# Startup rework: PE-side depthwise conv for two channel chunks, reordered weight staging and stores, new conv interleave

A Trainium2 kernel in raw Bass for eight cores, reviewed for correctness before it was run.

## The reference

~~~python
import jax, jax.numpy as jnp
from jax import lax
import numpy as np
D_MODEL = 1024
BATCH = 16
SEQ = 4096
DEPTH = 1
DEC_BATCH = 32
DEC_SEQ = 64
PAST_LEN = 4096
CHUNK = 64
D_MIX = D_MODEL
D_A = D_MIX // 2
D_B = D_MIX - D_A
D_IN = 2 * D_A + 3 * D_B
CONV_A_WIDTH = 31
CONV_B_WIDTH = 3
D_FF = -(-8 * D_MODEL // (3 * 256)) * 256
EPS = 1e-6
kernel_name = "hybrid_conformer_shortconv_stream_step"
def rms_norm(x, g):
    x32 = x.astype(jnp.float32)
    y = x32 * lax.rsqrt(jnp.mean(x32 * x32, axis=-1, keepdims=True) + EPS)
    return (y * g.astype(jnp.float32)).astype(x.dtype)
def layer_norm(x, g, b):
    x32 = x.astype(jnp.float32)
    mu = jnp.mean(x32, axis=-1, keepdims=True)
    xc = x32 - mu
    y = xc * lax.rsqrt(jnp.mean(xc * xc, axis=-1, keepdims=True) + EPS)
    return (y * g.astype(jnp.float32) + b.astype(jnp.float32)).astype(x.dtype)
def causal_dwconv(u, hist, w):
    k = w.shape[0]
    up = jnp.concatenate([hist.astype(u.dtype), u], axis=1)
    y = lax.conv_general_dilated(
        up, w[:, None, :].astype(u.dtype), window_strides=(1,), padding="VALID",
        dimension_numbers=("NWC", "WIO", "NWC"), feature_group_count=u.shape[-1])
    return y, up[:, up.shape[1] - (k - 1):, :]
def mixer(h, hist_a, hist_b, w_in, conv_a_w, conv_a_b, ln_g, ln_b, conv_b_w, w_out):
    p = jnp.einsum("btd,de->bte", h, w_in)
    a_val, a_gate, g_b, g_c, v = jnp.split(
        p, [D_A, 2 * D_A, 2 * D_A + D_B, 2 * D_A + 2 * D_B], axis=-1)
    a = a_val * jax.nn.sigmoid(a_gate)
    a, new_a = causal_dwconv(a, hist_a, conv_a_w)
    a = jax.nn.silu(layer_norm(a + conv_a_b, ln_g, ln_b))
    u, new_b = causal_dwconv(g_c * v, hist_b, conv_b_w)
    bo = g_b * u
    out = jnp.einsum("bte,ed->btd", jnp.concatenate([a, bo], axis=-1), w_out)
    return out, new_a, new_b
def swiglu(h, w_gate_up, w_down):
    gu = jnp.einsum("btd,df->btf", h, w_gate_up)
    g, u = jnp.split(gu, 2, axis=-1)
    return jnp.einsum("btf,fd->btd", jax.nn.silu(g) * u, w_down)
def setup_inputs(seed: int = 0) -> dict:
    key = jax.random.key(seed)
    ks = jax.random.split(key, 20)
    n = jax.random.normal
    f32 = jnp.float32
    return {
        "x_prompt": n(ks[0], (BATCH, SEQ, D_MODEL), f32),
        "x_sample": n(ks[1], (DEC_BATCH, DEC_SEQ, D_MODEL), f32),
        "cache_conv_a": 0.5 * n(ks[2], (DEPTH, DEC_BATCH, CONV_A_WIDTH - 1, D_A), f32),
        "cache_conv_b": 0.5 * n(ks[3], (DEPTH, DEC_BATCH, CONV_B_WIDTH - 1, D_B), f32),
        "norm_mix_pre": 1.0 + 0.01 * n(ks[4], (DEPTH, D_MODEL), f32),
        "norm_mix_post": 1.0 + 0.01 * n(ks[5], (DEPTH, D_MODEL), f32),
        "w_in": n(ks[6], (DEPTH, D_MODEL, D_IN), f32) * D_MODEL ** -0.5,
        "conv_a_w": n(ks[7], (DEPTH, CONV_A_WIDTH, D_A), f32) * CONV_A_WIDTH ** -0.5,
        "conv_a_b": 0.01 * n(ks[8], (DEPTH, D_A), f32),
        "conv_a_ln_g": 1.0 + 0.01 * n(ks[9], (DEPTH, D_A), f32),
        "conv_a_ln_b": 0.01 * n(ks[10], (DEPTH, D_A), f32),
        "conv_b_w": n(ks[11], (DEPTH, CONV_B_WIDTH, D_B), f32) * CONV_B_WIDTH ** -0.5,
        "w_out": n(ks[12], (DEPTH, D_MIX, D_MODEL), f32) * D_MIX ** -0.5,
        "norm_ffn_pre": 1.0 + 0.01 * n(ks[13], (DEPTH, D_MODEL), f32),
        "norm_ffn_post": 1.0 + 0.01 * n(ks[14], (DEPTH, D_MODEL), f32),
        "w_gate_up": n(ks[15], (DEPTH, D_MODEL, 2 * D_FF), f32) * D_MODEL ** -0.5,
        "w_down": n(ks[16], (DEPTH, D_FF, D_MODEL), f32) * D_FF ** -0.5,
    }
def reference(x_prompt, x_sample, cache_conv_a, cache_conv_b, norm_mix_pre, norm_mix_post,
              w_in, conv_a_w, conv_a_b, conv_a_ln_g, conv_a_ln_b, conv_b_w, w_out,
              norm_ffn_pre, norm_ffn_post, w_gate_up, w_down):
    def run(x, hists_a, hists_b):
        new_as, new_bs = [], []
        for l in range(DEPTH):
            m, na, nb = mixer(rms_norm(x, norm_mix_pre[l]), hists_a[l], hists_b[l],
                              w_in[l], conv_a_w[l], conv_a_b[l], conv_a_ln_g[l],
                              conv_a_ln_b[l], conv_b_w[l], w_out[l])
            x = x + rms_norm(m, norm_mix_post[l])
            f = swiglu(rms_norm(x, norm_ffn_pre[l]), w_gate_up[l], w_down[l])
            x = x + rms_norm(f, norm_ffn_post[l])
            new_as.append(na)
            new_bs.append(nb)
        return x, jnp.stack(new_as), jnp.stack(new_bs)
    nb_p = x_prompt.shape[0]
    zeros_a = jnp.zeros((DEPTH, nb_p, CONV_A_WIDTH - 1, D_A), x_prompt.dtype)
    zeros_b = jnp.zeros((DEPTH, nb_p, CONV_B_WIDTH - 1, D_B), x_prompt.dtype)
    y_prompt, conv_a_prompt, conv_b_prompt = run(x_prompt, zeros_a, zeros_b)
    y_sample, conv_a_sample, conv_b_sample = run(x_sample, cache_conv_a, cache_conv_b)
    return (y_prompt, y_sample, conv_a_prompt, conv_b_prompt, conv_a_sample, conv_b_sample)
~~~

## The kernel before

This version passed the check below.

Parts that the change does not touch are left out, as marked.

~~~python
import numpy as np
import concourse.bass as bass
import concourse.mybir as mybir
from concourse.bass_utils import run_bass_kernel_spmd
F32 = mybir.dt.float32
BF16 = mybir.dt.bfloat16
AF = mybir.ActivationFunctionType
ALU = mybir.AluOpType
D = 1024
DA = 512
DB = 512
DIN = 2560
DFF = 2816
KA = 31
KB = 3
EPS = 1e-6
NDC = 8
NFC = 22
NPAR = 37
RING = 8
NTMP = 9
N_CORES = 8
E_ORDER = [0, 4, 1, 5, 2, 6, 3, 7, 12, 16, 8, 13, 17, 9, 14, 18, 10, 15, 19, 11]
class _Op:
    __slots__ = ("eng", "fn", "deps", "idx", "signal", "dma_slot", "dma_val", "waits", "sigval")
class Prog:
    ENGS = ("pe", "act", "dve", "pool", "sp")
# ... lines 28 to 115 left out
class _Psum:
    def __init__(self):
        self.held = [False] * 8
        self.stamp = [0] * 8
        self.clock = 0
    def alloc1(self):
        free = [b for b in range(8) if not self.held[b]]
        assert free, "out of PSUM banks"
        b = min(free, key=lambda k: self.stamp[k])
        self.held[b] = True
        return b
    def alloc_pair(self):
        free = [b for b in range(0, 8, 2) if not self.held[b] and not self.held[b + 1]]
        assert free, "out of PSUM bank pairs"
        b = min(free, key=lambda k: max(self.stamp[k], self.stamp[k + 1]))
        self.held[b] = self.held[b + 1] = True
        return b
    def release(self, *banks):
        for b in banks:
            assert self.held[b]
# ... lines 136 to 138 left out
def build_program(NP, SEQ, NS, LS=64):
    assert SEQ % 512 == 0 and (NS * LS) % 128 == 0 and NS * (KA - 1) <= 128
    nc = bass.Bass("TRN2", target_bir_lowering=False)
    P = Prog()
    PS = _Psum()
    def din(name, shape, dt=F32):
        return nc.dram_tensor(name, list(shape), dt, kind="ExternalInput").ap()
    def dout(name, shape, dt=F32):
        return nc.dram_tensor(name, list(shape), dt, kind="ExternalOutput").ap()
# ... lines 148 to 171 left out
    ws_in = nc.dram_tensor("ws_in", [10, 128, 2048], BF16, kind="Internal").ap()
    ws_gu = nc.dram_tensor("ws_gu", [NFC, 128, 2048], BF16, kind="Internal").ap()
    ws_dn = nc.dram_tensor("ws_dn", [12, 128, 2048], BF16, kind="Internal").ap()
    from contextlib import ExitStack
    es = ExitStack()
    def sb(name, shape, dt=F32):
        return es.enter_context(nc.sbuf_tensor(name, list(shape), dt))
# ... lines 179 to 203 left out
    ps = es.enter_context(nc.psum_tensor("ps", [128, 4096], F32))
# ... lines 205 to 208 left out
    def new_tmp(pin=False):
        while True:
            i = cnt["tmp"] % NTMP
            cnt["tmp"] += 1
            if i not in tmp_pinned:
                break
        if pin:
            tmp_pinned.add(i)
        return tmp_t[i], ("tmp", i)
    def new_st():
# ... lines 219 to 230 left out
    def stage(which):
        kind, k = which
        if kind == "act":
            ap = actT[:, 8 * k:8 * k + 8, :].rearrange("p j t -> p (j t)").bitcast(F32)
            return ap, [("actT", j) for j in range(8 * k, 8 * k + 8)]
        if kind == "h":
            return h_t[:, 2 * k:2 * k + 2, :].rearrange("p t d -> p (t d)"), [("h", 2 * k), ("h", 2 * k + 1)]
        if kind == "xnT":
            return xnT[:].rearrange("p c t -> p (c t)").bitcast(F32), [("xnT", t) for t in range(4)]
        if kind == "xn":
            return xn_all[:].rearrange("p t d -> p (t d)").bitcast(F32), [("xn", t) for t in range(4)]
        bf, k = k // 2, k % 2
        return (x_t[bf][:, 2 * k:2 * k + 2, :].rearrange("p t d -> p (t d)"),
                [("x", bf, 2 * k), ("x", bf, 2 * k + 1)])
    ST_IN = [("act", 0), ("act", 1), ("h", 0), ("h", 1)]
    ncnv = {"in": 0, "gu": 0}
    late_stores = []
    pending = []
    gpool = {"ap": [("act", 0), ("act", 1)], "pos": 0}
    def set_pool(ap):
        gpool["ap"] = ap
        gpool["pos"] = 0
    def pool_of(kind, b):
        x = [("x", 2 * b.buf), ("x", 2 * b.buf + 1)]
        return {"pre": [("act", 0), ("act", 1)], "mid": x + [("act", 0)], "D": x + [("xnT", 0), ("xn", 0)]}[kind]
    stored = set()
    def cast_stage(rs):
        for item in list(pending):
            if rs is None or any(r in rs for r in item[0]):
                pending.remove(item)
                item[1]()
    def convert(kind, idx, slot, keep, pos):
        dst, dst_r = ring[slot], ("ring", slot)
        n = ncnv[kind]
        ncnv[kind] += 1
        if kind == "in":
            where = ST_IN[n % len(ST_IN)]
        else:
            where = gpool["ap"][gpool["pos"] % len(gpool["ap"])]
            gpool["pos"] += 1
        sap, srs = stage(where)
        src = w_in_v if kind == "in" else w_gu_v
        col = IN_COLS[idx] if kind == "in" else (idx % 2) * DFF + (idx // 2) * 256
        goff = 0 if kind == "in" else NDC
        cast_stage(srs)
        while len(late_stores) >= 3:
            late_stores.pop(0)[1]()
        P.op("sp", lambda e: e.dma_start(out=sap.rearrange("p (dc e) -> p dc e", dc=NDC), in_=src[:, :, col:col + 256]),
             writes=srs, dma_slot=("stg",) + where)
        if kind == "in":
            split = ["dve"] if idx < 4 else ["act"]
        else:
            split = ["act", "act", "act", "pool"] if len(gpool["ap"]) == 4 else ["act"]
        outs = [("ringp", slot, dc) for dc in range(NDC)]
        ws = ws_in if kind == "in" else ws_gu
        w = ("ws", kind, idx)
        def store():
            P.op("sp", lambda e: e.dma_start(out=ws[idx], in_=dst[:, :]),
                 reads=[dst_r] + outs, writes=[w], dma_slot=("wst", slot))
        def cast():
            free_slot(slot)
            for dc in range(NDC):
                en = split[dc % len(split)]
                sv, dv = sap[:, dc * 256:(dc + 1) * 256], dst[:, dc * 256:(dc + 1) * 256]
                g = gT[:, goff + dc:goff + dc + 1]
                wr = [outs[dc]] + ([dst_r] if dc == 0 else [])
                if en == "act":
                    P.op("act", lambda e, sv=sv, dv=dv, g=g: e.activation(out=dv, in_=sv, func=AF.Copy, scale=g),
                         reads=srs + ["gT"], writes=wr)
                else:
                    P.op(en, lambda e, sv=sv, dv=dv, g=g: e.tensor_scalar(out=dv, in0=sv, scalar1=g, scalar2=None, op0=ALU.mult),
                         reads=srs + ["gT"], writes=wr)
            if keep:
                late_stores.append((slot, store))
                stored.add((kind, idx))
        if kind == "in" and idx < 4:
            cast()
        else:
            pending.append((srs, cast, slot, pos))
        return outs
    def free_slot(slot):
        while any(v[0] == slot for v in late_stores):
            late_stores.pop(0)[1]()
    def flush_stores():
        while late_stores:
            late_stores.pop(0)[1]()
    class Ring:
        def __init__(self, seq):
            self.seq = seq
            self.pos = 0
            self.used = 0
            self.next = 0
            self.extra = {}
            self.turn = {}
        def emit(self):
# ... lines 326 to 334 left out
            else:
# ... lines 336 to 343 left out
                self.extra[n] = parts
        def fill(self):
            while self.pos < min(self.used + RING, len(self.seq), self.limit):
                self.emit()
# ... lines 348 to 353 left out
        lag = None
        def get(self, kind, idx):
            n = self.next
            assert self.seq[n] == (kind, idx), (self.seq[n], kind, idx)
# ... lines 358 to 364 left out
            return ring[slot], [("ring", slot)] + self.extra[n]
        def done(self, k):
            self.used += k
            self.fill()
    IN_COLS = [0, 512, 256, 768, 1536, 2048, 1024, 1792, 2304, 1280]
    P.op("sp", lambda e: e.dma_start(out=ident_f[:], in_=ident_in[:, :]), writes=["ident_f"], dma_slot="c0")
    pstage, pstage_r = new_tmp()
    P.op("sp", lambda e: e.dma_start(out=pstage[0:KA, :], in_=conv_a_w[:, :]), writes=[pstage_r], dma_slot="c2")
    P.op("sp", lambda e: e.dma_start(out=pstage[31:32, :], in_=conv_a_b[:, :]), writes=["ps1"], dma_slot="c3")
    P.op("sp", lambda e: e.dma_start(out=pstage[32:33, :], in_=ln_g[:, :]), writes=["ps2"], dma_slot="c4")
# ... lines 375 to 377 left out
    for k, g in enumerate((g_pre1, g_pre2)):
        P.op("sp", lambda e, k=k, g=g: e.dma_start(out=gstage[k * NDC:(k + 1) * NDC, 0:128],
                                                   in_=g[0, :].rearrange("(dc p) -> dc p", p=128)),
             writes=[("gs", k)] + ([gstage_r] if k == 0 else []), dma_slot=("c7", k))
    P.op("dve", lambda e: e.tensor_copy(out=ident_b[:], in_=ident_f[:]), reads=["ident_f"], writes=["ident_b"])
    P.op("dve", lambda e: e.memset(ones_f[:], 1.0 / DA), writes=["ones_f"])
    P.op("dve", lambda e: e.memset(neghalf[:], -0.5), writes=["neghalf"])
    P.op("dve", lambda e: e.memset(eps_t[:], EPS), writes=["eps_t"])
    def load_gb():
        for i, g in enumerate((g_post1, g_post2)):
            P.op("act", lambda e, i=i, g=g: e.dma_start(out=gb_t[i][:], in_=g[0, :].partition_broadcast(128)),
                 writes=[("gb", i)], dma_slot=("c1", i))
    tb = PS.alloc1()
    def _ptr(e):
        ins = None
        for c in range(4):
            ins = e.transpose(out=bank(tb)[:, c * 64:c * 64 + NPAR], in_=pstage[0:NPAR, c * 128:(c + 1) * 128],
                              identity=ident_f[0:NPAR, 0:NPAR])
        ins = e.transpose(out=bank(tb)[:, 256:272], in_=gstage[0:16, 0:128], identity=ident_f[0:16, 0:16])
        return ins
    P.op("pe", _ptr, reads=[pstage_r, "ps1", "ps2", "ps3", "ps4", "ident_f", gstage_r, ("gs", 0), ("gs", 1)], writes=[("ps", tb)])
    P.op("dve", lambda e: e.tensor_copy(out=gT[:], in_=bank(tb)[:, 256:272]), reads=[("ps", tb)], writes=["gT"])
    P.op("dve", lambda e: e.tensor_copy(out=pT[:], in_=bank(tb)[:, 0:256].rearrange("p (c k) -> p c k", k=64)[:, 0:4, 0:NPAR]),
         reads=[("ps", tb)], writes=["pT"])
    P.op("dve", lambda e: e.tensor_scalar(out=pT[:, :, 0:KA], in0=pT[:, :, 0:KA], scalar1=0.5, scalar2=None, op0=ALU.mult),
         reads=["pT"], writes=["pT"])
    PS.release(tb)
    def prep_out_dn(after):
        for q in range(2):
            P.op("pool", lambda e, q=q: e.dma_start(out=wo_sb[:, 4 * q:4 * q + 4, :], in_=w_out_v[:, 4 * q:4 * q + 4, :]),
                 reads=after, writes=[("wo", q)], dma_slot=("prep_out", q))
        for half in range(2):
            for q in range(6):
                nfc = 4 if q < 5 else 2
                P.op("pool", lambda e, half=half, q=q, nfc=nfc: e.dma_start(
                    out=ws_dn_v[half * 6 + q, :, 0:nfc, :], in_=w_dn_v[:, 4 * q:4 * q + nfc, half * 512:(half + 1) * 512]),
                    writes=[("ws", "dn", half * 6 + q)], dma_slot=("prep_dn", half * 6 + q))
    def rstd(ss, ss_r, n=1, en="pool"):
        r, r_r = new_st4()
        if en == "act":
            P.op("act", lambda e: e.activation(out=r[:, 0:n], in_=ss[:, 0:n], func=AF.Ln, bias=eps_t[:, 0:1]),
                 reads=[ss_r, "eps_t"], writes=[r_r])
            P.op("act", lambda e: e.activation(out=r[:, 0:n], in_=r[:, 0:n], func=AF.Exp, scale=-0.5), reads=[r_r], writes=[r_r])
            return r, r_r
        t, t_r = new_st4()
        P.op("pool", lambda e: e.tensor_scalar(out=t[:, 0:n], in0=ss[:, 0:n], scalar1=EPS, scalar2=None, op0=ALU.add),
             reads=[ss_r], writes=[t_r])
        P.op("pool", lambda e: e.tensor_tensor(out=r[:, 0:n], in0=t[:, 0:n], in1=neghalf[:, 0:1].broadcast_to([128, n]), op=ALU.pow),
             reads=[t_r, "neghalf"], writes=[r_r])
        return r, r_r
    def norm_tr(xn, xn_r, dstT, dst_name, tt):
        b = PS.alloc1()
        pb = bank(b).bitcast(BF16)
        def _tr(e):
# ... lines 432 to 434 left out
            return ins
        P.op("pe", _tr, reads=[xn_r, "ident_b"], writes=[("ps", b)])
        P.op("act", lambda e: e.activation(out=dstT[:, :, tt * 128:(tt + 1) * 128],
                                           in_=pb.rearrange("p (c t) -> p c t", t=128), func=AF.Copy),
             reads=[("ps", b)], writes=[(dst_name, tt)])
        PS.release(b)
    def dma_tr(xn, xn_r, dstT, dst_name, tt):
        P.op("sp", lambda e: e.dma_start_transpose(out=dstT[:, :, tt * 128:(tt + 1) * 128], in_=xn),
# ... lines 443 to 445 left out
    def make_blocks():
        blks = []
        for s in range(NP):
            nb = SEQ // 512
            for k in range(nb):
                b = Blk()
                b.kind = "p"
                b.nseg, b.L, b.TT = 1, 512, 4
                b.first, b.last = (k == 0), (k == nb - 1)
                b.seqs = [s]
                b.xrows = [x_p[s, k * 512 + t * 128:k * 512 + (t + 1) * 128, :] for t in range(4)]
# ... lines 457 to 484 left out
    nblk = len(blocks)
    def aview(buf, c, b, lo, n, hist):
        w = hist + b.L
        v = buf[:, c, 0:b.nseg * w].rearrange("p (s l) -> p s l", s=b.nseg)
# ... lines 489 to 554 left out
    def win_mm(b, piece, q):
        N = b.TT * 128
        bk = PS.alloc1()
        slot, srs = piece
        wv = slot.rearrange("p (dc e) -> p dc e", dc=NDC)
        def _mm(e):
            ins = None
            for dc in range(NDC):
# ... lines 563 to 567 left out
    def p1_chunk(b, c, pv, pg, aux=None):
        N = b.TT * 128
# ... lines 570 to 582 left out
    def phaseA1p1(b):
        for c in range(4):
# ... lines 585 to 589 left out
            yield
    def p2_get(g):
        return W.get("in", 4 + 3 * g), W.get("in", 5 + 3 * g), W.get("in", 6 + 3 * g)
    def p2_chunk(b, c, pieces, mid=None):
        N = b.TT * 128
# ... lines 595 to 597 left out
        bgc = win_mm(b, pc, q)
        if mid is not None:
            mid(c)
        bgb = win_mm(b, pg, q)
        vs, vs_r = new_tmp()
        P.op("act", lambda e: e.activation(out=vs[:, 0:N], in_=bank(bvv, N), func=AF.Copy),
             reads=[("ps", bvv)], writes=[vs_r])
        P.op("dve", lambda e: e.tensor_tensor(
            out=aview(cv_ext, c, b, KB - 1, b.L, KB - 1), in0=nview(bank(bgc, N), b), in1=nview(vs[:, 0:N], b), op=ALU.mult),
            reads=[("ps", bgc), vs_r], writes=[("bbody", c)])
        u, u_r = new_tmp()
        P.op("dve", lambda e: e.tensor_scalar(
            out=nview(u[:, 0:N], b), in0=aview(cv_ext, c, b, 0, b.L, KB - 1), scalar1=pT[:, c, 34:35], scalar2=None, op0=ALU.mult),
            reads=[("bbody", c), ("bhist", c), "pT"], writes=[u_r])
        for k in range(1, KB):
            P.op("dve", lambda e, k=k: e.scalar_tensor_tensor(
                out=nview(u[:, 0:N], b), in0=aview(cv_ext, c, b, k, b.L, KB - 1), scalar=pT[:, c, 34 + k:35 + k],
                in1=nview(u[:, 0:N], b), op0=ALU.mult, op1=ALU.add),
                reads=[("bbody", c), ("bhist", c), "pT", u_r], writes=[u_r])
        mh, mh_r = b.mh[c]
        P.op("dve", lambda e: e.tensor_tensor(out=mh[:, 0:N], in0=bank(bgb, N), in1=u[:, 0:N], op=ALU.mult),
             reads=[("ps", bgb), u_r], writes=[mh_r])
        PS.release(bgc, bvv, bgb)
    def phaseA1p2(b, mid=None):
        for c in range(4):
            if c % 2 == 0:
                pieces = p2_get(c // 2)
            p2_chunk(b, c, pieces, mid)
            if c % 2 == 1:
                W.done(3)
            yield
    def phase_conv(b, skew=3, kpe=0):
        N = b.TT * 128
        acv = [nview(ac_t[:, c, 0:N], b) for c in range(4)]
        def first(c):
            P.op("act", lambda e: e.activation(out=acv[c], in_=aview(a_ext, c, b, 0, b.L, KA - 1), func=AF.Identity,
                                               scale=pT[:, c, 0:1], bias=pT[:, c, 31:32]),
                 reads=[("abody", c), ("ahist", c), "pT"], writes=[("ac", c)])
        def rest():
            for _, c, k in sorted((k + skew * c, c, k) for c in range(4) for k in range(kpe if c == 3 and kpe else 1, KA)):
                P.op("dve", lambda e, c=c, k=k: e.scalar_tensor_tensor(
                    out=acv[c], in0=aview(a_ext, c, b, k, b.L, KA - 1), scalar=pT[:, c, k:k + 1], in1=acv[c],
                    op0=ALU.mult, op1=ALU.add),
                    reads=[("abody", c), ("ahist", c), "pT", ("ac", c)], writes=[("ac", c)])
                yield
        return first, rest()
    def phase_tail(b, which, cs=range(4), en="pool"):
        buf, K1, body, hist = (a_ext, KA - 1, "abody", "ahist") if which == "a" else (cv_ext, KB - 1, "bbody", "bhist")
        if b.last:
            if which == "a":
                dst = na_p if b.kind == "p" else na_s
            else:
                dst = nb_p if b.kind == "p" else nb_s
            for si, s in enumerate(b.seqs):
                tb1 = PS.alloc1()
                def _t1(e, si=si, tb1=tb1):
                    ins = None
                    for c in range(4):
                        ins = e.transpose(out=bank(tb1)[0:K1, c * 128:(c + 1) * 128],
                                          in_=aview(buf, c, b, b.L, K1, K1)[:, si, :], identity=ident_f[:])
                    return ins
                P.op("pe", _t1, reads=[(body, c) for c in range(4)] + [(hist, c) for c in range(4)] + ["ident_f"],
                     writes=[("ps", tb1)])
                og, og_r = new_tmp()
                osc = 0.5 if which == "a" else 1.0
                P.op("act", lambda e, tb1=tb1, og=og, osc=osc: e.activation(out=og[0:K1, :], in_=bank(tb1)[0:K1, :], func=AF.Copy, scale=osc),
                     reads=[("ps", tb1)], writes=[og_r])
                PS.release(tb1)
                P.op("act", lambda e, s=s, og=og: e.dma_start(out=dst[s, :, :], in_=og[0:K1, :]),
                     reads=[og_r], writes=[("out", which, b.kind, s)], dma_slot=("o" + which, si))
        else:
# ... lines 669 to 671 left out
    def phase_ln(b):
        N = b.TT * 128
        def tadd(o, o_r, x, x_r, y, y_r):
            P.op("dve", lambda e: e.tensor_tensor(out=o, in0=x, in1=y, op=ALU.add), reads=[x_r, y_r], writes=[o_r])
        sqs = []
        for c in range(4):
            sq, sq_r = new_tmp(pin=True)
            P.op("act", lambda e, c=c, sq=sq: e.activation(out=sq[:, 0:N], in_=ac_t[:, c, 0:N], func=AF.Square),
                 reads=[("ac", c)], writes=[sq_r])
            sqs.append((sq[:, 0:N], sq_r))
        s0, s0_r = new_tmp(pin=True)
        s1, s1_r = new_tmp()
        tadd(s0[:, 0:N], s0_r, ac_t[:, 0, 0:N], ("ac", 0), ac_t[:, 1, 0:N], ("ac", 1))
        tadd(s1[:, 0:N], s1_r, ac_t[:, 2, 0:N], ("ac", 2), ac_t[:, 3, 0:N], ("ac", 3))
        tadd(s0[:, 0:N], s0_r, s0[:, 0:N], s0_r, s1[:, 0:N], s1_r)
        tadd(sqs[0][0], sqs[0][1], *sqs[0], *sqs[1])
        tadd(sqs[2][0], sqs[2][1], *sqs[2], *sqs[3])
        tadd(sqs[0][0], sqs[0][1], *sqs[0], *sqs[2])
        yield
        bm = PS.alloc1()
        be = PS.alloc1()
        P.op("pe", lambda e: e.matmul(out=bank(bm, N), lhsT=ones_f[:], rhs=s0[:, 0:N], start=True, stop=True),
             reads=[s0_r, "ones_f"], writes=[("ps", bm)])
        P.op("pe", lambda e: e.matmul(out=bank(be, N), lhsT=ones_f[:], rhs=sqs[0][0], start=True, stop=True),
             reads=[sqs[0][1], "ones_f"], writes=[("ps", be)])
        for _, r in sqs:
            tmp_pinned.discard(r[1])
        tmp_pinned.discard(s0_r[1])
        msq, msq_r = new_tmp()
        P.op("act", lambda e: e.activation(out=msq[:, 0:N], in_=bank(bm, N), func=AF.Square), reads=[("ps", bm)], writes=[msq_r])
        rs, rs_r = new_tmp(pin=True)
        P.op("dve", lambda e: e.tensor_tensor(out=rs[:, 0:N], in0=bank(be, N), in1=msq[:, 0:N], op=ALU.subtract),
             reads=[("ps", be), msq_r], writes=[rs_r])
        PS.release(be)
        P.op("act", lambda e: e.activation(out=rs[:, 0:N], in_=rs[:, 0:N], func=AF.Ln, bias=eps_t[:, 0:1]),
             reads=[rs_r, "eps_t"], writes=[rs_r])
        P.op("act", lambda e: e.activation(out=rs[:, 0:N], in_=rs[:, 0:N], func=AF.Exp, scale=-0.5), reads=[rs_r], writes=[rs_r])
        yield
        for c in range(4):
            z, z_r = new_tmp()
            P.op("dve", lambda e, c=c, z=z: e.tensor_tensor(out=z[:, 0:N], in0=ac_t[:, c, 0:N], in1=bank(bm, N), op=ALU.subtract),
                 reads=[("ac", c), ("ps", bm)], writes=[z_r])
            P.op("dve", lambda e, z=z: e.tensor_tensor(out=z[:, 0:N], in0=z[:, 0:N], in1=rs[:, 0:N], op=ALU.mult),
                 reads=[z_r, rs_r], writes=[z_r])
            P.op("act", lambda e, c=c, z=z: e.activation(out=mixT[:, c, 0:N], in_=z[:, 0:N], func=AF.Silu,
                                                        scale=pT[:, c, 32:33], bias=pT[:, c, 33:34]),
                 reads=[z_r, "pT"], writes=[("mixT", c)])
            if c == 3:
                PS.release(bm)
                tmp_pinned.discard(rs_r[1])
            if c % 2 == 1:
# ... lines 723 to 726 left out
    def put_y():
        while yq:
            b, u = yq.pop(0)
            P.op("sp", lambda e, b=b, u=u: e.dma_start(out=b.yrows[u], in_=b.h[:, u, :]),
                 reads=[hres(b, u)], writes=[("out", "y", b.bi, u)], dma_slot=("y", u))
    def phaseB(b, en="pool"):
        T = {}
        def sa(tt):
            pb = PS.alloc_pair()
            def _mm(e):
                ins = None
                for half in range(2):
# ... lines 739 to 776 left out
        return [lambda f=f, tt=tt: f(tt) for f, tt in order[cut:]]
    def hn_tr(b, tt):
        if tt < b.TT and b.bi >= 1:
            dma_tr(xn_t[tt], ("xn", tt), hnT, "hnT", tt)
        elif tt < b.TT:
            norm_tr(xn_t[tt], ("xn", tt), hnT, "hnT", tt)
    def phaseD(b):
        N = b.TT * 128
        for j in range(NFC):
# ... lines 786 to 788 left out
            pb = PS.alloc_pair()
            def _mm(e, pg=pg, pu=pu, pb=pb, q=q):
                ins = None
                for gu, pc in enumerate((pg, pu)):
# ... lines 793 to 806 left out
            yield
    def phaseE_half(b, half):
        banks = []
        for _ in range((b.TT + 1) // 2):
# ... lines 811 to 815 left out
        for q in range(6):
            nfc = 4 if q < 5 else 2
            slot, srs = W.get("dn", half * 6 + q)
            sl = slot.rearrange("p (fc d) -> p fc d", fc=4)
            def _mm(e, q=q, nfc=nfc, sl=sl):
                ins = None
                for f in range(nfc):
# ... lines 823 to 849 left out
    def phaseE_epi(b, allfirst=False):
        banks = b.ebanks
        r4, r4_r = b.er4
        ts = {}
        def stt(tt, half):
            t, t_r = new_tmp()
            r = r4[:, tt:tt + 1]
# ... lines 857 to 865 left out
            ts[tt, half] = (t, t_r)
        def add(tt, half):
            t, t_r = ts[tt, half]
            P.op("dve", lambda e: e.tensor_tensor(
                out=b.h[:, tt, half * 512:(half + 1) * 512], in0=b.h[:, tt, half * 512:(half + 1) * 512], in1=t[:], op=ALU.add),
                reads=[hres(b, tt), t_r], writes=[hres(b, tt)])
        if allfirst:
            for u in range(b.TT):
                stt(u, 1)
                tmp_pinned.add(ts[u, 1][1][1])
            yield
        for tt in range(0, b.TT, 2):
            if not allfirst:
                for u in (tt, tt + 1):
                    stt(u, 1)
# ... lines 881 to 884 left out
            for u in (tt, tt + 1):
                stt(u, 0)
                add(u, 1)
                add(u, 0)
                yq.append((b, u))
            if allfirst:
                put_y()
            yield
    def step(g, n=1):
        for _ in range(n):
            next(g, None)
    def drain(g):
        for _ in g:
            pass
    seq = [("in", k) for k in range(10)]
    for i in range(nblk):
        seq += [("gu", k) for k in range(NFC)] + [("dn", k) for k in range(12)]
        if i + 2 < nblk:
            seq += [("in", k) for k in range(10)]
    W = Ring(seq)
    none = iter(())
    NLATE = 2
    def run(fs):
        for f in fs:
            f()
    KPE = 28
    def diag(k):
        if k < 12:
            ap = actT[:, 16:22, :].rearrange("p j t -> p (j t)").bitcast(F32)
            return ap[:, k * 128:(k + 1) * 128], [("actT", 16 + k // 2), ("dg", k)]
        i, j = (k - 12) // 8, (k - 12) % 8
        return gb_t[i][:, j * 128:(j + 1) * 128], [("gb", i), ("dg", k)]
    def build_diags():
        for k in range(KPE):
            ap, rs = diag(k)
            P.op("dve", lambda e, ap=ap, k=k: e.tensor_scalar(out=ap, in0=ident_f[:], scalar1=pT[:, 3, k:k + 1], scalar2=None, op0=ALU.mult),
                 reads=["ident_f", "pT"], writes=[rs[1]])
    def pe_conv(b, bk, ks):
        def _mm(e):
            ins = None
            for k in ks:
                ins = e.matmul(out=bank(bk), lhsT=diag(k)[0], rhs=a_ext[:, 3, k:k + 512], start=(k == 0), stop=(k == KPE - 1))
            return ins
        rs = [r for k in ks for r in diag(k)[1]]
        P.op("pe", _mm, reads=rs + [("abody", 3), ("ahist", 3)], writes=[("ps", bk)])
    def startup():
        b0, b1 = blocks[0], blocks[1]
        load_x(b0, "sp")
        build_diags()
        W.limit = 1
        W.fill()
        phase_hist(b0)
        phase0_sq(b0)
        W.limit = 4
        W.fill()
        load_x(b1, "sp")
        phase0_scale(b0)
        phase0_tr(b0)
        W.limit = 8
        W.fill()
        first, conv = phase_conv(b0, 5, KPE)
        cbk = PS.alloc1()
        P1 = [W.get("in", k) for k in range(4)]
        for c in range(4):
            p1_chunk(b0, c, P1[c // 2 * 2], P1[c // 2 * 2 + 1])
            if c < 3:
                first(c)
            step(conv, (4, 10, 6, 6)[c])
            if c == 1:
                phase0_sq(b1)
        pe_conv(b0, cbk, range(10))
        phase0_scale(b1)
        step(conv, 20)
        phase0_tr(b1)
        aux = []
        for c in range(4):
            ap = h_t[:, c // 2, (c % 2) * 512:(c % 2) * 512 + 512]
            aux.append((nview(ap, b1), [("h", c // 2), ("hx", c)] if c % 2 == 0 else [("hx", c)]))
        cast_stage(None)
        for c in range(4):
            p1_chunk(b1, c, P1[c // 2 * 2], P1[c // 2 * 2 + 1], aux)
            step(conv, 4)
        pe_conv(b0, cbk, range(10, KPE))
        W.limit = 10
        W.done(4)
        prep_out_dn([("actT", 8)])
        P2 = p2_get(0)
        for c in range(2):
            p2_chunk(b0, c, P2)
            phase_tail(b0, "b", [c], "dve")
            step(conv, 3)
        P.op("act", lambda e: e.activation(out=ac_t[:, 3, :], in_=bank(cbk), func=AF.Identity, bias=pT[:, 3, 31:32]),
             reads=[("ps", cbk), "pT"], writes=[("ac", 3)])
        PS.release(cbk)
        load_gb()
        cast_stage(None)
        W.limit = 12
        W.fill()
        for c in range(2):
            p2_chunk(b1, c, P2)
            step(conv, 3)
        W.done(3)
        P2 = p2_get(1)
        for c in range(2, 4):
            p2_chunk(b0, c, P2)
            phase_tail(b0, "b", [c], "dve")
            step(conv, 3)
        cast_stage(None)
        W.limit = 14
        W.fill()
        flush_stores()
        drain(conv)
        phase_tail(b0, "a", range(4), "dve")
        cast_stage(None)
        W.limit = len(seq)
        W.fill()
        ln = phase_ln(b0)
        step(ln, 2)
        for c in range(4):
            dst = aview(a_ext, c, b1, KA - 1, b1.L, KA - 1)
            P.op("act", lambda e, dst=dst, c=c: e.activation(out=dst, in_=aux[c][0], func=AF.Copy),
                 reads=[("h", c // 2), ("hx", c)], writes=[("abody", c)])
        drain(ln)
        first, b1.conv = phase_conv(b1)
        for c in range(4):
            first(c)
        btail = phaseB(b0, "act")
        p2_chunk(b1, 2, P2)
        run(btail)
        step(b1.conv, 3)
        p2_chunk(b1, 3, P2)
        step(b1.conv, 3)
        set_pool(pool_of("D", b0))
        W.done(3)
        W.lag = 3
        for tt in range(b0.TT):
            hn_tr(b0, tt)
        phase_tail(b1, "b")
    def driver():
        startup()
        epi = none
        for i in range(nblk):
            cur = blocks[i]
            b = blocks[i + 1] if i + 1 < nblk else None
            nb = blocks[i + 2] if i + 2 < nblk else None
            conv = b.conv if b is not None else none
            ln = none
            early = b is not None and nb is None
            late = i < NLATE
            if i < NLATE:
                cast_stage([("actT", j) for j in range(NFC)])
            if nb is not None and not late:
                load_x(nb)
            for j, _ in enumerate(phaseD(cur)):
                if b is not None and b.last and j == 3:
                    phase_tail(b, "b")
                if b is None:
                    step(epi)
                step(conv, 8 if early else 4)
                if early and j >= 16:
                    if j == 16:
                        drain(conv)
                        phase_tail(b, "a")
                        ln = phase_ln(b)
                    step(ln)
                if nb is not None and late and j == 17:
                    cast_stage(None)
                    flush_stores()
                    load_x(nb, "sp")
                if nb is not None and j == (20 if late else 7):
                    phase0_sq(nb)
                if nb is not None and not late and j == 13:
                    phase0_scale(nb)
                if nb is not None and not late and j == 15:
                    phase0_tr(nb)
            set_pool(pool_of("pre", cur))
            for j, _ in enumerate(phaseE_half(cur, 0)):
                step(conv, 4)
                if nb is not None and late and j == 0:
                    phase0_scale(nb)
                if nb is not None and late and j == 3:
                    phase0_tr(nb)
            drain(conv)
            if b is not None and not early:
                if not b.last:
                    phase_tail(b, "a")
                ln = phase_ln(b)
            if early:
                drain(ln)
                run(phaseB(b))
            for j, _ in enumerate(phaseE_half(cur, 1)):
                if j >= 1:
                    step(ln)
                if early and j >= 3 and j - 3 < b.TT:
                    hn_tr(b, j - 3)
                if b is not None and not early and b.last and j == 3:
                    phase_tail(b, "a")
                if nb is not None and j == 3:
                    load_cache(nb)
            drain(ln)
            epi = phaseE_epi(cur, nb is None)
            if nb is None:
                step(epi)
                if b is None:
                    drain(epi)
                    put_y()
                continue
            for _ in phaseA1p1(nb):
                step(epi)
                step(ln)
            drain(epi)
            drain(ln)
            phase_hist(nb)
            first, nb.conv = phase_conv(nb)
            for c in range(4):
                first(c)
            put_y()
            btail = phaseB(b)
            set_pool(pool_of("mid", b))
            for c, _ in enumerate(phaseA1p2(nb)):
                if c == 0:
                    run(btail)
                    hn_tr(b, 0)
                if c == 1:
                    for tt in range(1, 4):
                        hn_tr(b, tt)
                step(nb.conv, (0, 2, 3, 3)[c])
                if c == 2:
                    set_pool(pool_of("D", b))
            if not nb.last:
                phase_tail(nb, "b")
    driver()
    out_res = [r for r in P.lastw if isinstance(r, tuple) and r and r[0] == "out"]
    P.op("sp", lambda e: e.nop(), reads=out_res)
    P.finalize()
    dma_slots = list(P.dma_cnt.keys())
    esem = {e: es.enter_context(nc.semaphore(f"sem_{e}")) for e in Prog.ENGS}
    dsem = {s: es.enter_context(nc.semaphore(f"dsem_{i}")) for i, s in enumerate(dma_slots)}
    with nc.Block() as block:
        @block.tensor
        def _(e):
            P.emit_engine("pe", e, esem, dsem)
        @block.scalar
        def _(e):
# ... lines 1129 to 1133 left out
        def _(e):
            P.emit_engine("pool", e, esem, dsem)
        @block.sync
        def _(e):
# ... lines 1138 to 1170 left out
def kernel(**inputs):
    B, SEQ = inputs["x_prompt"].shape[0], inputs["x_prompt"].shape[1]
    BS, LS = inputs["x_sample"].shape[0], inputs["x_sample"].shape[1]
    NP, NS = B // N_CORES, BS // N_CORES
# ... lines 1175 to 1179 left out
~~~

## The change

The change shortens startup. Taps 1–8 of conv chunk 0 move onto the tensor engine as diagonal matmuls, chunk 3 keeps only taps 1–20 there, and a vector add folds each PSUM result into `ac_t`. Weight staging is prefetched earlier, casts are spread over ScalarE and GpSimd, and the down-projection prep is split from the output-projection prep. The second block's work is also reordered so that the first block's layer norm starts sooner.

~~~diff
--- before.py
+++ after.py
@@ -244,13 +244,15 @@
                 [("x", bf, 2 * k), ("x", bf, 2 * k + 1)])
     ST_IN = [("act", 0), ("act", 1), ("h", 0), ("h", 1)]
     ncnv = {"in": 0, "gu": 0}
     late_stores = []
+    LATE = [3]
     pending = []
-    gpool = {"ap": [("act", 0), ("act", 1)], "pos": 0}
-    def set_pool(ap):
+    gpool = {"ap": [("act", 0), ("act", 1)], "pos": 0, "split": ["act"]}
+    def set_pool(ap, split=None):
         gpool["ap"] = ap
         gpool["pos"] = 0
+        gpool["split"] = split if split is not None else (["act", "act", "act", "pool"] if len(ap) == 4 else ["act"])
     def pool_of(kind, b):
         x = [("x", 2 * b.buf), ("x", 2 * b.buf + 1)]
         return {"pre": [("act", 0), ("act", 1)], "mid": x + [("act", 0)], "D": x + [("xnT", 0), ("xn", 0)]}[kind]
     stored = set()
@@ -272,16 +274,16 @@
         src = w_in_v if kind == "in" else w_gu_v
         col = IN_COLS[idx] if kind == "in" else (idx % 2) * DFF + (idx // 2) * 256
         goff = 0 if kind == "in" else NDC
         cast_stage(srs)
-        while len(late_stores) >= 3:
+        while len(late_stores) >= LATE[0]:
             late_stores.pop(0)[1]()
         P.op("sp", lambda e: e.dma_start(out=sap.rearrange("p (dc e) -> p dc e", dc=NDC), in_=src[:, :, col:col + 256]),
              writes=srs, dma_slot=("stg",) + where)
         if kind == "in":
-            split = ["dve"] if idx < 4 else ["act"]
+            split = ["dve"] if idx < 4 else (["act", "act", "act", "pool"] if idx < 8 else ["act"])
         else:
-            split = ["act", "act", "act", "pool"] if len(gpool["ap"]) == 4 else ["act"]
+            split = gpool["split"]
         outs = [("ringp", slot, dc) for dc in range(NDC)]
         ws = ws_in if kind == "in" else ws_gu
         w = ("ws", kind, idx)
         def store():
@@ -401,18 +403,19 @@
          reads=[("ps", tb)], writes=["pT"])
     P.op("dve", lambda e: e.tensor_scalar(out=pT[:, :, 0:KA], in0=pT[:, :, 0:KA], scalar1=0.5, scalar2=None, op0=ALU.mult),
          reads=["pT"], writes=["pT"])
     PS.release(tb)
-    def prep_out_dn(after):
+    def prep_out(after):
         for q in range(2):
             P.op("pool", lambda e, q=q: e.dma_start(out=wo_sb[:, 4 * q:4 * q + 4, :], in_=w_out_v[:, 4 * q:4 * q + 4, :]),
                  reads=after, writes=[("wo", q)], dma_slot=("prep_out", q))
+    def prep_dn(after):
         for half in range(2):
             for q in range(6):
                 nfc = 4 if q < 5 else 2
                 P.op("pool", lambda e, half=half, q=q, nfc=nfc: e.dma_start(
                     out=ws_dn_v[half * 6 + q, :, 0:nfc, :], in_=w_dn_v[:, 4 * q:4 * q + nfc, half * 512:(half + 1) * 512]),
-                    writes=[("ws", "dn", half * 6 + q)], dma_slot=("prep_dn", half * 6 + q))
+                    reads=after, writes=[("ws", "dn", half * 6 + q)], dma_slot=("prep_dn", half * 6 + q))
     def rstd(ss, ss_r, n=1, en="pool"):
         r, r_r = new_st4()
         if en == "act":
             P.op("act", lambda e: e.activation(out=r[:, 0:n], in_=ss[:, 0:n], func=AF.Ln, bias=eps_t[:, 0:1]),
@@ -625,21 +628,30 @@
             p2_chunk(b, c, pieces, mid)
             if c % 2 == 1:
                 W.done(3)
             yield
-    def phase_conv(b, skew=3, kpe=0):
+    def phase_conv(b, skew=3, pe=None, addkey=None):
         N = b.TT * 128
         acv = [nview(ac_t[:, c, 0:N], b) for c in range(4)]
+        pe = pe or {}
         def first(c):
             P.op("act", lambda e: e.activation(out=acv[c], in_=aview(a_ext, c, b, 0, b.L, KA - 1), func=AF.Identity,
                                                scale=pT[:, c, 0:1], bias=pT[:, c, 31:32]),
                  reads=[("abody", c), ("ahist", c), "pT"], writes=[("ac", c)])
         def rest():
-            for _, c, k in sorted((k + skew * c, c, k) for c in range(4) for k in range(kpe if c == 3 and kpe else 1, KA)):
-                P.op("dve", lambda e, c=c, k=k: e.scalar_tensor_tensor(
-                    out=acv[c], in0=aview(a_ext, c, b, k, b.L, KA - 1), scalar=pT[:, c, k:k + 1], in1=acv[c],
-                    op0=ALU.mult, op1=ALU.add),
-                    reads=[("abody", c), ("ahist", c), "pT", ("ac", c)], writes=[("ac", c)])
+            order = [(k + skew * c, c, k) for c in range(4) for k in range(1 + (len(pe[c][1]) if c in pe else 0), KA)]
+            order += [(addkey[c], c, None) for c in pe]
+            for _, c, k in sorted(order, key=lambda v: v[0]):
+                if k is None:
+                    bk = pe[c][0]
+                    P.op("dve", lambda e, c=c, bk=bk: e.tensor_tensor(out=ac_t[:, c, 0:N], in0=bank(bk, N), in1=ac_t[:, c, 0:N], op=ALU.add),
+                         reads=[("ps", bk), ("ac", c)], writes=[("ac", c)])
+                    PS.release(bk)
+                else:
+                    P.op("dve", lambda e, c=c, k=k: e.scalar_tensor_tensor(
+                        out=acv[c], in0=aview(a_ext, c, b, k, b.L, KA - 1), scalar=pT[:, c, k:k + 1], in1=acv[c],
+                        op0=ALU.mult, op1=ALU.add),
+                        reads=[("abody", c), ("ahist", c), "pT", ("ac", c)], writes=[("ac", c)])
                 yield
         return first, rest()
     def phase_tail(b, which, cs=range(4), en="pool"):
         buf, K1, body, hist = (a_ext, KA - 1, "abody", "ahist") if which == "a" else (cv_ext, KB - 1, "bbody", "bhist")
@@ -687,10 +699,10 @@
         tadd(sqs[0][0], sqs[0][1], *sqs[0], *sqs[1])
         tadd(sqs[2][0], sqs[2][1], *sqs[2], *sqs[3])
         tadd(sqs[0][0], sqs[0][1], *sqs[0], *sqs[2])
         yield
-        bm = PS.alloc1()
-        be = PS.alloc1()
+        bm = PS.alloc_pair()
+        be = bm + 1
         P.op("pe", lambda e: e.matmul(out=bank(bm, N), lhsT=ones_f[:], rhs=s0[:, 0:N], start=True, stop=True),
              reads=[s0_r, "ones_f"], writes=[("ps", bm)])
         P.op("pe", lambda e: e.matmul(out=bank(be, N), lhsT=ones_f[:], rhs=sqs[0][0], start=True, stop=True),
              reads=[sqs[0][1], "ones_f"], writes=[("ps", be)])
@@ -906,30 +918,36 @@
     NLATE = 2
     def run(fs):
         for f in fs:
             f()
-    KPE = 28
-    def diag(k):
-        if k < 12:
+    PET = {0: list(range(1, 9)), 3: list(range(1, 21))}
+    def diag(c, k):
+        n = k - 1
+        if c == 0:
+            return (mixT[:, 0:4, :].rearrange("p j t -> p (j t)").bitcast(F32)[:, n * 128:(n + 1) * 128],
+                    [("mixT", n // 2), ("dg", c, k)])
+        if n < 12:
             ap = actT[:, 16:22, :].rearrange("p j t -> p (j t)").bitcast(F32)
-            return ap[:, k * 128:(k + 1) * 128], [("actT", 16 + k // 2), ("dg", k)]
-        i, j = (k - 12) // 8, (k - 12) % 8
-        return gb_t[i][:, j * 128:(j + 1) * 128], [("gb", i), ("dg", k)]
+            return ap[:, n * 128:(n + 1) * 128], [("actT", 16 + n // 2), ("dg", c, k)]
+        return gb_t[0][:, (n - 12) * 128:(n - 11) * 128], [("gb", 0), ("dg", c, k)]
     def build_diags():
-        for k in range(KPE):
-            ap, rs = diag(k)
-            P.op("dve", lambda e, ap=ap, k=k: e.tensor_scalar(out=ap, in0=ident_f[:], scalar1=pT[:, 3, k:k + 1], scalar2=None, op0=ALU.mult),
-                 reads=["ident_f", "pT"], writes=[rs[1]])
-    def pe_conv(b, bk, ks):
+        for c in PET:
+            for k in PET[c]:
+                ap, rs = diag(c, k)
+                P.op("dve", lambda e, ap=ap, c=c, k=k: e.tensor_scalar(out=ap, in0=ident_f[:], scalar1=pT[:, c, k:k + 1], scalar2=None, op0=ALU.mult),
+                     reads=["ident_f", "pT"], writes=[rs[1]])
+    def pe_conv(bk, c, ks):
         def _mm(e):
             ins = None
             for k in ks:
-                ins = e.matmul(out=bank(bk), lhsT=diag(k)[0], rhs=a_ext[:, 3, k:k + 512], start=(k == 0), stop=(k == KPE - 1))
+                ins = e.matmul(out=bank(bk), lhsT=diag(c, k)[0], rhs=a_ext[:, c, k:k + 512],
+                               start=(k == PET[c][0]), stop=(k == PET[c][-1]))
             return ins
-        rs = [r for k in ks for r in diag(k)[1]]
-        P.op("pe", _mm, reads=rs + [("abody", 3), ("ahist", 3)], writes=[("ps", bk)])
+        rs = [r for k in ks for r in diag(c, k)[1]]
+        P.op("pe", _mm, reads=rs + [("abody", c), ("ahist", c)], writes=[("ps", bk)])
     def startup():
         b0, b1 = blocks[0], blocks[1]
+        LATE[0] = 9
         load_x(b0, "sp")
         build_diags()
         W.limit = 1
         W.fill()
@@ -941,80 +959,79 @@
         phase0_scale(b0)
         phase0_tr(b0)
         W.limit = 8
         W.fill()
-        first, conv = phase_conv(b0, 5, KPE)
-        cbk = PS.alloc1()
+        flush_stores()
+        pbk = {0: PS.alloc1(), 3: PS.alloc1()}
+        first, conv = phase_conv(b0, 5, {c: (pbk[c], PET[c]) for c in PET}, {0: 26.5, 3: 99})
         P1 = [W.get("in", k) for k in range(4)]
         for c in range(4):
             p1_chunk(b0, c, P1[c // 2 * 2], P1[c // 2 * 2 + 1])
-            if c < 3:
-                first(c)
-            step(conv, (4, 10, 6, 6)[c])
-            if c == 1:
+            first(c)
+            step(conv, (4, 5, 7, 0)[c])
+            if c == 2:
                 phase0_sq(b1)
-        pe_conv(b0, cbk, range(10))
+        pe_conv(pbk[0], 0, PET[0])
         phase0_scale(b1)
-        step(conv, 20)
+        cast_stage([("actT", 0), ("actT", 8)])
+        W.limit = 10
+        W.done(4)
         phase0_tr(b1)
+        cast_stage([("h", 0), ("h", 2)])
+        pe_conv(pbk[3], 3, PET[3][:10])
+        step(conv, 31)
         aux = []
         for c in range(4):
             ap = h_t[:, c // 2, (c % 2) * 512:(c % 2) * 512 + 512]
             aux.append((nview(ap, b1), [("h", c // 2), ("hx", c)] if c % 2 == 0 else [("hx", c)]))
-        cast_stage(None)
         for c in range(4):
             p1_chunk(b1, c, P1[c // 2 * 2], P1[c // 2 * 2 + 1], aux)
             step(conv, 4)
-        pe_conv(b0, cbk, range(10, KPE))
-        W.limit = 10
-        W.done(4)
-        prep_out_dn([("actT", 8)])
+        prep_out([("actT", 8)])
+        cast_stage(None)
+        set_pool([("h", 1), ("act", 0), ("act", 1), ("xnT", 0), ("act", 0)], ["act"])
+        W.limit = 12
+        W.fill()
         P2 = p2_get(0)
         for c in range(2):
             p2_chunk(b0, c, P2)
             phase_tail(b0, "b", [c], "dve")
-            step(conv, 3)
-        P.op("act", lambda e: e.activation(out=ac_t[:, 3, :], in_=bank(cbk), func=AF.Identity, bias=pT[:, 3, 31:32]),
-             reads=[("ps", cbk), "pT"], writes=[("ac", 3)])
-        PS.release(cbk)
+            step(conv, 2)
+        cast_stage(None)
+        gpool["split"] = ["pool"]
+        P2b = p2_get(1)
+        for c in range(2, 4):
+            p2_chunk(b0, c, P2b)
+            phase_tail(b0, "b", [c], "dve")
+            step(conv, 2)
+        pe_conv(pbk[3], 3, PET[3][10:])
         load_gb()
-        cast_stage(None)
-        W.limit = 12
-        W.fill()
-        for c in range(2):
-            p2_chunk(b1, c, P2)
-            step(conv, 3)
+        W.limit = len(seq)
         W.done(3)
-        P2 = p2_get(1)
-        for c in range(2, 4):
-            p2_chunk(b0, c, P2)
-            phase_tail(b0, "b", [c], "dve")
-            step(conv, 3)
-        cast_stage(None)
-        W.limit = 14
-        W.fill()
+        prep_dn([("actT", 0)])
         flush_stores()
         drain(conv)
         phase_tail(b0, "a", range(4), "dve")
-        cast_stage(None)
-        W.limit = len(seq)
-        W.fill()
         ln = phase_ln(b0)
         step(ln, 2)
         for c in range(4):
             dst = aview(a_ext, c, b1, KA - 1, b1.L, KA - 1)
-            P.op("act", lambda e, dst=dst, c=c: e.activation(out=dst, in_=aux[c][0], func=AF.Copy),
+            P.op("dve", lambda e, dst=dst, c=c: e.tensor_copy(out=dst, in_=aux[c][0]),
                  reads=[("h", c // 2), ("hx", c)], writes=[("abody", c)])
         drain(ln)
+        for c in range(2):
+            p2_chunk(b1, c, P2)
+        cast_stage(None)
         first, b1.conv = phase_conv(b1)
         for c in range(4):
             first(c)
         btail = phaseB(b0, "act")
-        p2_chunk(b1, 2, P2)
+        p2_chunk(b1, 2, P2b)
         run(btail)
         step(b1.conv, 3)
-        p2_chunk(b1, 3, P2)
+        p2_chunk(b1, 3, P2b)
         step(b1.conv, 3)
+        LATE[0] = 3
         set_pool(pool_of("D", b0))
         W.done(3)
         W.lag = 3
         for tt in range(b0.TT):
@@ -1039,9 +1056,9 @@
                 if b is not None and b.last and j == 3:
                     phase_tail(b, "b")
                 if b is None:
                     step(epi)
-                step(conv, 8 if early else 4)
+                step(conv, 8 if early else ((2 if j < 8 else 4) if i == 0 else 4))
                 if early and j >= 16:
                     if j == 16:
                         drain(conv)
                         phase_tail(b, "a")
@@ -1058,9 +1075,9 @@
                 if nb is not None and not late and j == 15:
                     phase0_tr(nb)
             set_pool(pool_of("pre", cur))
             for j, _ in enumerate(phaseE_half(cur, 0)):
-                step(conv, 4)
+                step(conv, 7 if i == 0 else 4)
                 if nb is not None and late and j == 0:
                     phase0_scale(nb)
                 if nb is not None and late and j == 3:
                     phase0_tr(nb)
@@ -1103,11 +1120,9 @@
             set_pool(pool_of("mid", b))
             for c, _ in enumerate(phaseA1p2(nb)):
                 if c == 0:
                     run(btail)
-                    hn_tr(b, 0)
-                if c == 1:
-                    for tt in range(1, 4):
+                    for tt in range(4):
                         hn_tr(b, tt)
                 step(nb.conv, (0, 2, 3, 3)[c])
                 if c == 2:
                     set_pool(pool_of("D", b))
~~~

## The check

The check is the build for the chip, then a run in the instruction-level simulator with its race detector on. The run must end, and the outputs must be finite and agree with the reference within bounds. The ways it can end:

A. it passes
B. a data race: two accesses to the same memory (SBUF, PSUM or DRAM) that nothing orders, a PSUM bank conflict among them
C. a semaphore race: a wait that different increments can meet, or an increment or clear that is not ordered with a wait and can change what the wait sees
D. deadlock or hang: instructions wait on each other for ever, whether the build finds the cycle, the simulator stops, or the run times out
E. NaN or inf turns up in an output or on the way
F. wrong values: finite, but they differ from the reference by more than the check allows
G. a read of memory that was never written or still holds another tile's data, or an access out of bounds
H. the build refuses the kernel: no space, an operand or instruction that the hardware rules do not allow, or a check of the builder such as low-precision accumulation
I. the chip stops the program with an error

## The review, before the run

**Least trusted place: the interleave in `phase_conv` against the step counts in `startup`.** Dependencies follow the order in which ops are recorded, so a conv tap must be recorded after its chunk's `p1_chunk` and `first(c)`.

The list is `(k + skew * c, c, k)` with skew 5, sorted on the key alone. Chunk 0 now starts at `1 + len(pe[0][1])` = 9, so its smallest key is 9. Chunk 1 still starts at k=1, so its keys begin at 6. The order is:
- c1k1 (6), c1k2 (7), c1k3 (8)
- c0k9 (9), c1k4 (9), c0k10, c1k5, c0k11, c1k6
- c2k1 (11), ...

The loop runs `p1_chunk(b0, 0)`, `first(0)`, then `step(conv, 4)`. Those four ops are c1k1, c1k2, c1k3 and c0k9. Three of them read `a_ext[:, 1, k:k+512]` and `ac_t[:, 1]`. `("abody", 1)` is written by `p1_chunk(b0, 1)`, and `("ac", 1)` is first written by `first(1)`, both in the next trip.

At k=1 only 29 of the 512 columns are history; the other 483 are the unwritten body. No shown startup code writes `ac_t[:, 1]` earlier. The old list began with c0k1..c0k4, so its `step(conv, 4)` was safe.

The tracker sees no earlier writer and so adds no wait. `first(1)` is then ordered after these ops and overwrites `ac_t[:, 1]`. That wipes the garbage and loses taps 1–3 of chunk 1 for the first 512 tokens. If the simulator tolerated the read, the values would be finite but wrong: 3 of 31 taps missing in 128 channels. With never-written SBUF held as NaN, the bad read comes first.

The other boundary holds: c2k1 is the tenth op and 4+5=9 ops precede chunk 2. Chunk 3's taps start at key 36, well after `first(3)`.

**Checked and found safe**
- Tap coverage: `first` gives tap 0 plus bias. PE gives 1–8 (c0) and 1–20 (c3); DVE gives 9–30 and 21–30. The sets are complete and disjoint.
- Adds: key 26.5 is op 56. By then 16+31 steps are spent and `pe_conv(pbk[0], ...)` is recorded. Key 99 runs at `drain(conv)`, after both halves of chunk 3.
- PSUM: `pbk` holds two banks, while p1 takes two and p2 three, out of eight. Both are released before the first `alloc_pair` in `phase_ln`. Accumulation has one start and one stop per private bank.
- `phase_ln` pair in steady state: phaseE's visible half-1 allocation is two pairs, and the other single-bank uses are short-lived. A pair remains.
- Diagonals: eight fit in `mixT[:, 0:4]`, twelve in `actT[:, 16:22]`, eight in `gb_t[0]`. `pe_conv` reads the underlying resource, so phase_ln's writes and `load_gb` wait. Staging stays below `actT` 16.
- Ring: early `W.done(4)` only stages pieces 8 and 9. Their casts into slots 0 and 1 wait for `cast_stage(None)` after the last `p1_chunk(b1)`. Gate/up pieces 2–4 target slots 4–6 and are cast after `p2_chunk(b1, 0..1, P2)`.
- `LATE[0] = 9`: `free_slot` still flushes a slot's store before recasting.
- Staging `("h", 1)` covers h 2 and 3; `aux` lives in h 0 and 1. The copy back reads both `("h", c // 2)` and `("hx", c)`.
- `xnT` staging before `p2_chunk(b1)` needs b1's transposed input elsewhere. That code is hidden, but b0 and b1 already coexisted before the change, and placing `hn_tr(b0)` last suggests b1 sits in `hnT`.
- Deadlock: every dependency points backwards in one recorded order, and DMA slots are reused only after their readers.
- Steady-state conv order: a stable key-only sort gives the same sequence as before.

**Chances:** A 4%, B 3%, C 1%, D 2%, E 23%, F 23%, G 41%, H 3%, I 0%.

Forecast: G

## The result

The version read memory that it had not written, or went out of bounds.

~~~text
RuntimeError: Attempt to read data for sbuf tensor a_ext (id: 21) accessed memory that's partially uninitialized
~~~

## The repair

A later version passed the same check. Against the failing version:

~~~diff
--- before.py
+++ after.py
@@ -632,19 +632,19 @@
     def phase_conv(b, skew=3, pe=None, addkey=None):
         N = b.TT * 128
         acv = [nview(ac_t[:, c, 0:N], b) for c in range(4)]
         pe = pe or {}
         def first(c):
             P.op("act", lambda e: e.activation(out=acv[c], in_=aview(a_ext, c, b, 0, b.L, KA - 1), func=AF.Identity,
                                                scale=pT[:, c, 0:1], bias=pT[:, c, 31:32]),
                  reads=[("abody", c), ("ahist", c), "pT"], writes=[("ac", c)])
         def rest():
-            order = [(k + skew * c, c, k) for c in range(4) for k in range(1 + (len(pe[c][1]) if c in pe else 0), KA)]
+            order = [(k + skew * c - (len(pe[c][1]) if c == 0 and c in pe else 0), c, k) for c in range(4) for k in range(1 + (len(pe[c][1]) if c in pe else 0), KA)]
             order += [(addkey[c], c, None) for c in pe]
             for _, c, k in sorted(order, key=lambda v: v[0]):
                 if k is None:
                     bk = pe[c][0]
                     P.op("dve", lambda e, c=c, bk=bk: e.tensor_tensor(out=ac_t[:, c, 0:N], in0=bank(bk, N), in1=ac_t[:, c, 0:N], op=ALU.add),
                          reads=[("ps", bk), ("ac", c)], writes=[("ac", c)])
                     PS.release(bk)
                 else:
                     P.op("dve", lambda e, c=c, k=k: e.scalar_tensor_tensor(
@@ -956,19 +956,19 @@
         W.limit = 4
         W.fill()
         load_x(b1, "sp")
         phase0_scale(b0)
         phase0_tr(b0)
         W.limit = 8
         W.fill()
         flush_stores()
         pbk = {0: PS.alloc1(), 3: PS.alloc1()}
-        first, conv = phase_conv(b0, 5, {c: (pbk[c], PET[c]) for c in PET}, {0: 26.5, 3: 99})
+        first, conv = phase_conv(b0, 5, {c: (pbk[c], PET[c]) for c in PET}, {0: 18.5, 3: 99})
         P1 = [W.get("in", k) for k in range(4)]
         for c in range(4):
             p1_chunk(b0, c, P1[c // 2 * 2], P1[c // 2 * 2 + 1])
             first(c)
             step(conv, (4, 5, 7, 0)[c])
             if c == 2:
                 phase0_sq(b1)
         pe_conv(pbk[0], 0, PET[0])
         phase0_scale(b1)
~~~

## Which parts matter

Each of these was run through the same check:

- only the part of the repair at lines 641 to 641 (from `order = [(k + skew * c, c, k) for c in range(4) for k in range(1 + (le`) of the failing version: passed the check
- only the part of the repair at lines 965 to 965 (from `first, conv = phase_conv(b0, 5, {c: (pbk[c], PET[c]) for c in PET}, {0`) of the failing version: read memory that it had not written, or went out of bounds, as before

## Why

The fault is in how `phase_conv` orders the vector-engine taps, set against the step counts in `startup`. The changed line is:

`order = [(k + skew * c, c, k) for c in range(4) for k in range(1 + (len(pe[c][1]) if c in pe else 0), KA)]`

For b0 the skew is 5, and `PET[0]` gives taps 1 to 8 of chunk 0 to the tensor engine. Chunk 0 on the vector engine therefore starts at k=9, and its smallest key rises to 9. Chunk 1 still starts at k=1, with key 1+5=6. The list is sorted on the key alone, so it begins c1k1 (6), c1k2 (7), c1k3 (8), c0k9 (9), c1k4 (9).

The loop in `startup` runs `p1_chunk`, then `first(c)`, then `step(conv, (4, 5, 7, 0)[c])`. On the trip with c=0, only chunk 0 has been produced. The four steps taken there are c1k1, c1k2, c1k3 and c0k9. Three of them belong to a chunk whose `p1_chunk` and `first` come on the next trip.

The op c1k1 reads 512 columns of `a_ext` starting at column 1. Columns 0 to 29 are history, so 29 of the columns read are history and 483 are body. `phase_hist(b0)` has already been called, and no shown code has filled the body of chunk 1. That is the "partially uninitialized" read of `a_ext` in the message. The same ops also take `acv[1]` as `in1` before `first(1)` writes it, though the message names only `a_ext`.

Before the change, chunk 0 started at k=1, so the first four ops were c0k1 to c0k4, and the same count of 4 was safe.

The repair at line 641 subtracts `len(pe[c][1])`, here 8, from chunk 0's keys. They become 1 to 22. The first four ops are then c0k9 to c0k12. The next five, after `first(1)`, are c0k13, c0k14, c1k1, c0k15 and c1k2, so c1k1 is the seventh op and follows its producer. The first chunk-2 tap is the 18th op. Only 16 ops are stepped through the end of the c=2 trip, so it also follows `first(2)`. This is a cure, because the taps are now recorded after their inputs. It passed the check when run alone.

The repair at line 965, from 26.5 to 18.5, has nothing to do with the fault. Alone it left the same class of failure, since it does not touch the front of the list. It only moves the add of chunk 0's PSUM result:
- With line 641 alone, the add is the 60th op. It is reached during the four `step(conv, 4)` calls after `step(conv, 31)`, since 16+31+16=63.
- With both lines, it is the 40th op, inside `step(conv, 31)`.

Either way it is recorded after `pe_conv(pbk[0], 0, PET[0])`, which follows the 16th op. The visible effect is that the bank is released sooner.

The body of `p1_chunk` and the dependency tracker are left out above. That `p1_chunk(b0, 1)` writes `("abody", 1)`, and that the tracker adds no wait for a resource without an earlier writer, are inferred from the resource names, the message and the passing repair. Which of the three early chunk-1 taps raised the error is not printed; in recorded order c1k1 is first.

## On a chip

Yes, by the code's order, though not run: the three early taps would work on whatever bytes lay in `a_ext` and `ac_t`, and `first(1)` would then overwrite `ac_t[:, 1]`. Taps 1 to 3 of chunk 1 would be missing from b0's convolution, and the layer norm would spread the error over all of b0's conv-A channels, with no error raised as far as anything shown says. This rests on the shown code and on the hidden tracker keeping recorded order.

## The review in hindsight

The review named the fault and chose the right letter. The deciding step was to write out the sorted list with real keys ("Chunk 0 now starts at `1 + len(pe[0][1])` = 9, so its smallest key is 9. Chunk 1 still starts at k=1, so its keys begin at 6") and lay `step(conv, 4)` against it. The split of 29 history and 483 body columns fits the word "partially" in the message.

It also compared with the old list, which explains why the same count of 4 had been safe. It checked the other boundary too: c2k1 is the tenth op, against nine steps taken before chunk 2. Its position for the add, op 56, is correct, and the repair runs confirm that the add's key was not at fault.

One small flaw lies in the weights. Having found a read of a buffer with no earlier writer, it still gave 23% each to NaN and to wrong values, although the second required the simulator to let a read of never-written memory pass without stopping.

## What to carry to other kernels

When a kernel records ops from a generator in key order and advances it by fixed step counts, removing items from the front of one stream can move the other streams forward. Write out the first ops of the new order and check each one against what has been produced at that step. Adjust the keys or the counts together with the removed items; here, shifting chunk 0's keys by the number of taps removed from it was enough on its own to pass the check.
